# A change to a kernel

A Trainium2 kernel in Tile. Each change is traced through the code before it is run; then its result is given, and at the end why.

## The inputs

From the reference program:

~~~python
D_MODEL = 1024
BATCH = 1
SEQ = 512
DEPTH = 1
DEC_BATCH = 1
DEC_SEQ = 64
PAST_LEN = 256
CHUNK = 64
ML_HEADS = 4
ML_DHEAD = D_MODEL // ML_HEADS
ML_WIDTH = ML_HEADS * ML_DHEAD
CONV_W = 4
ATT_HEADS = 16
ATT_DHEAD = D_MODEL // ATT_HEADS
ATT_WIDTH = ATT_HEADS * ATT_DHEAD
BAND_CHUNKS = 8
MAX_REL = 128
D_FF = ((8 * D_MODEL) // 3 + 127) // 128 * 128
ALPHA = (2.0 * DEPTH) ** 0.25
BETA = (8.0 * DEPTH) ** -0.25
LN_EPS = 1e-5
NEG_INF = -1e30
SEG_SIZES = (ML_WIDTH,) * 4 + (ML_HEADS,) * 2 + (ATT_WIDTH,) * 3 + (D_MODEL,) * 2
SPLIT_IDX = [int(s) for s in np.cumsum(SEG_SIZES)[:-1]]
IN_WIDTH = int(sum(SEG_SIZES))
kernel_name = 'hybrid_streaming_mlstm_bandattn_step'
~~~

The reference program's inputs, by name, type and shape:

~~~text
x_prompt: float32 [1, 512, 1024]
x_sample: float32 [1, 64, 1024]
state_ml_conv: float32 [1, 1, 3, 2048]
state_ml_C: float32 [1, 1, 4, 256, 256]
state_ml_n: float32 [1, 1, 4, 256]
state_ml_m: float32 [1, 1, 4]
cache_att_k: float32 [1, 1, 256, 16, 64]
cache_att_v: float32 [1, 1, 256, 16, 64]
w_in: float32 [1, 1024, 9224]
b_ml_i: float32 [1, 4]
b_ml_f: float32 [1, 4]
ml_conv_w: float32 [1, 4, 2048]
ml_conv_b: float32 [1, 2048]
ml_norm_g: float32 [1, 1024]
att_rel_bias: float32 [1, 16, 257]
w_ml_proj: float32 [1, 1024, 1024]
w_att_proj: float32 [1, 1024, 1024]
w_out: float32 [1, 1024, 1024]
ffn1_w_gu: float32 [1, 1024, 5632]
ffn1_w_down: float32 [1, 2816, 1024]
ffn2_w_gu: float32 [1, 1024, 5632]
ffn2_w_down: float32 [1, 2816, 1024]
ln1_g: float32 [1, 1024]
ln1_b: float32 [1, 1024]
ln2_g: float32 [1, 1024]
ln2_b: float32 [1, 1024]
ln3_g: float32 [1, 1024]
ln3_b: float32 [1, 1024]
~~~

## The kernel

This version passes the check below. Parts that the changes do not touch are left out, as marked.

~~~python
import heapq
from collections import deque
from contextlib import ExitStack
import concourse.bass as bass
import concourse.tile as tile
from concourse import mybir
from concourse.masks import make_identity
from concourse._compat import with_exitstack
F32 = mybir.dt.float32
F32R = mybir.dt.float32r
I32 = mybir.dt.int32
AF = mybir.ActivationFunctionType
ALU = mybir.AluOpType
PSUM = bass.MemoryType.PSUM
P = 128
NP_ = 512
NS = 64
T = NP_ + NS
D = 1024
KT = D // P
FF = 2816
FT = FF // P
HALVES_ = ((0, 256), (256, 320)), ((0, 320), (320, 256))
BLOCK2, BLOCK3 = (0, 128), (0, 128, 192)
BLOCKS_ = (BLOCK2, BLOCK3), (BLOCK3, BLOCK2)
NPAST = 256
ALPHA = 2.0 ** 0.25
EPS = 1e-5
NEG = -1e30
C_LN = 0
# ... lines 31 to 35 left out
class Order:
    def __init__(self):
        self.now = 0.0
        self.heap = []
        self.seq = 0
        self.bg = deque()
        self.bg_t = 0.0
# ... lines 43 to 45 left out
    def pop(self):
        t, _, fn = heapq.heappop(self.heap)
        self.now = max(self.now, t)
        fn()
    def tick(self):
        while self.heap and self.heap[0][0] <= self.now:
            self.pop()
        while self.bg and self.bg_t <= self.now:
            self.bg_t = self.now + self.bg[0][0]
            if next(self.bg[0][1], self) is self:
                self.bg.popleft()
    def force(self, cond):
        while not cond():
            if self.heap:
                self.pop()
            elif next(self.bg[0][1], self) is self:
                self.bg.popleft()
    def drain(self):
        while self.heap:
            self.pop()
@with_exitstack
def tile_layer(ctx: ExitStack, tc: tile.TileContext, ins, outs):
    nc = tc.nc
    PE, ACT, DVE, POOL, SP = nc.tensor, nc.scalar, nc.vector, nc.gpsimd, nc.sync
    ctx.enter_context(tc.manual_schedule(engines={mybir.EngineType.PE}))
    od = Order()
    HALVES, BLOCKS = list(HALVES_[0]), list(BLOCKS_[0])
    later = od.later
    const = ctx.enter_context(tc.tile_pool(name="const", bufs=1))
    wpool = ctx.enter_context(tc.tile_pool(name="wpool", bufs=2))
    slots = ctx.enter_context(tc.tile_pool(name="slots", bufs=24))
    psum = ctx.enter_context(tc.tile_pool(name="psum", bufs=4, space=PSUM))
    uid = [0]
    def hot(off):
        def wrap(fn):
            def run(*a, **k):
                with tc.high_priority(offset=off):
                    return fn(*a, **k)
            return run
        return wrap
    def nm(s):
        uid[0] += 1
        return f"{s}_{uid[0]}"
    def slot(dt, pool=None, tag="s", **kw):
        return (pool or slots).tile([P, T], dt, tag=tag, name=nm(tag), **kw)
    def bank(tag="aux"):
        return psum.tile([P, 512], F32, tag=tag, name=nm(tag))
    def f(ap):
        return ap.bitcast(F32)
# ... lines 95 to 102 stand in the diff
        mm(ps, wh, xh, start, False)
        mm(ps, wh, xl, False, False)
        mm(ps, wl, xh, False, stop)
    def transpose(out, in_, idn):
        PE.transpose(out, in_, idn)
        od.now += 110
    def act(out, in_, func=AF.Copy, **kw):
        ACT.activation(out, in_, func, **kw)
    def tt(out, a, b, op, eng=None):
        return (eng or DVE).tensor_tensor(out, a, b, op=op)
    def stt(out, a, s, b, op0, op1):
        DVE.scalar_tensor_tensor(out=out, in0=a, scalar=s, in1=b, op0=op0, op1=op1)
    def ts(out, a, s1, s2, op0, op1=None, eng=None):
        kw = {} if op1 is None else {"op1": op1}
        (eng or DVE).tensor_scalar(out=out, in0=a, scalar1=s1, scalar2=s2, op0=op0, **kw)
    def pround(out, in_):
        ts(out, in_, 1.0, 0.0, ALU.mult, ALU.add, eng=POOL)
    NWB = 4
# ... lines 121 to 126 stand in the diff
    CPF = (4, 5, 6, 7)
# ... lines 128 to 134 stand in the diff
        while True:
            c = wst["conv"]
            if wst["dma"] < min(len(plan), c + 2):
                i = wst["dma"]
                raws[i] = wpool.tile([P, 1024], F32, tag="wr", name=nm("wr"), bufs=2)
                src = plan[i][1]
# ... lines 141 to 147 stand in the diff
                if plan[c][0] == "if":
                    r3 = raw[:, :n].rearrange("p (k c) -> p k c", c=64)
                    h3 = hi.rearrange("p (k c) -> p k c", c=P)
                    act(h3[:, :, 0:64], r3)
                    tt(h3[:, :, 64:128], r3, f(h3[:, :, 0:64]), ALU.subtract)
                    parts[c] = (hi, None)
                else:
                    lo = wpool.tile([P, 1024], F32R, tag="wl", name=nm("wl"), bufs=NWB)
                    step = n if plan[c][0] not in PIECES else 512
                    for a in range(0, n, step):
                        act(hi[:, a:a + step], raw[:, a:a + step])
                        tt(lo[:, a:a + step], raw[:, a:a + step], f(hi[:, a:a + step]), ALU.subtract,
                           POOL if plan[c][0] in ON_POOL else DVE)
                    parts[c] = (hi, lo)
                wst["conv"] += 1
                continue
            return
    def take(key):
        c = wst["taken"]
        assert plan[c][0] == key, (plan[c][0], key)
        wst["taken"] += 1
        if wst["conv"] <= c:
            pump(1)
        assert c in parts
        later(300, pump)
        return c
    def done(c):
        del parts[c]
        wst["done"] += 1
        later(50, pump)
    NORMAL = (((0,), (0,)), ((0,), (1,)))
# ... lines 179 to 183 left out
    class Act:
        def __init__(self, parts_=None):
            self.p = parts_ or []
            self.ready = None
        def get(self, k, hf):
            if self.ready is not None:
                od.force(lambda: (k, hf) in self.ready)
            return self.p[k]
    def gemm(tiles, xs, cbs, passes=NORMAL, tags=None):
        ids = {}
        pss = {}
        last = {}
        for p, (tl, _) in enumerate(passes):
            for t in tl:
                last[t] = p
        for p, (tl, hl) in enumerate(passes):
            nch = len(tiles[tl[0]])
            k0 = 0
            for c in range(nch):
                for t in tl:
                    if (t, c) not in ids:
                        ids[t, c] = take(tiles[t][c][0])
                nk = tiles[tl[0]][c][1]
                for i in range(nk):
                    k = k0 + i
                    ww = slice(i * P, (i + 1) * P)
                    st, sp = k == 0, c == nch - 1 and i == nk - 1
                    for t in tl:
                        wh, wl = parts[ids[t, c]]
                        for hf in hl:
                            if (t, hf) not in pss:
                                pss[t, hf] = bank(tags[t] if tags else "mm")
                            xh, xl = xs.get(k, hf)
                            o = pss[t, hf][:, :HALVES[hf][1]]
                            mm(o, wh[:, ww], hs(xh, hf), st, False)
                            mm(o, wh[:, ww], hs(xl, hf), False, sp and wl is None)
                            if wl is not None:
                                mm(o, wl[:, ww], hs(xh, hf), False, sp)
                            od.tick()
                for t in tl:
                    if last[t] == p:
                        done(ids[t, c])
                k0 += nk
            for t in tl:
                for hf in hl:
                    cbs[t](hf, pss[t, hf][:, :HALVES[hf][1]])
    def one(key):
# ... lines 231 to 240 stand in the diff
    def plan_in(cols_):
        for c in cols_:
            plan.append((("in", c), w_in[c]))
    plan_ffn(1)
    plan_in((48, 40, 32))
    plan.append(("if", ins["w_if"]))
    for j in range(1, KT):
        plan_in((48 + j, 40 + j, 32 + j))
    plan_in(range(64, 72))
    plan += [(("ap", j), ins["w_ap"][j]) for j in range(KT)]
    for h in range(4):
        plan_in((8 + 2 * h, 9 + 2 * h, 2 * h, 2 * h + 1, 24 + 2 * h, 25 + 2 * h, 16 + 2 * h, 17 + 2 * h))
    plan_in(range(56, 64))
# ... lines 254 to 270 stand in the diff
        load_x(0, k0)
        SP.dma_start(w0[:, 1, ww], ins["w_gu1"][FT, :, ww])
    for k0 in range(0, KT, 2):
        load_x(1, k0)
    cols = const.tile([P, NCOL], F32, name="cols")
    SP.dma_start(cols, ins["cols"])
    one_ = const.tile([P, P], F32, name="one")
    POOL.memset(one_, 1.0)
    ident = const.tile([P, P], F32, name="ident")
    make_identity(nc, ident)
    ones_r = const.tile([P, P], F32R, name="ones_r")
    act(ones_r, one_, scale=1.0 / P)
    mhalf = const.tile([P, 8], F32, name="mhalf")
    POOL.memset(mhalf, -0.5)
    ones_d = const.tile([P, P], F32, name="ones_d")
    POOL.memset(ones_d, 1.0 / D)
    onec = const.tile([P, 1], F32, name="onec")
    POOL.memset(onec, 1.0 / D)
    def ccol(i):
        return cols[:, i:i + 1]
    idle = bank()
    for _ in range(WARM):
# ... lines 293 to 300 stand in the diff
            hi, lo = parts[c]
            act(hi[:, ww], w0[:, c, ww])
            tt(lo[:, ww], w0[:, c, ww], f(hi)[:, ww], ALU.subtract)
            if c < 2:
                split_x(0, k0 + c)
    for k in range(KT):
        split_x(1, k)
    first.close()
    def rsqrt_cols(pool, v, n, tag):
# ... lines 310 to 317 stand in the diff
            self.d = {}
            self.d0 = None
            self.out = Act([None] * KT)
            self.out.ready = set()
            self.prepared = set()
        def cb(self, j):
            return lambda hf, ps: self.collect(j, hf, ps)
        def half(self, j, hf):
            if j not in self.d:
                self.d[j] = slot(F32)
            return hs(self.d[j], hf)
        def residual(self, j, hf):
            dh = self.half(j, hf)
            xh, xl = self.xs.p[j]
            stt(dh, hs(f(xh), hf), self.scale, hs(self.c0, hf), ALU.mult, ALU.subtract)
            stt(dh, hs(f(xl), hf), self.scale, dh, ALU.mult, ALU.add)
            self.prepared.add((j, hf))
        def collect(self, j, hf, ps):
            dh = self.half(j, hf)
            if j == 0:
                xh, xl = self.xs.p[j]
                stt(dh, hs(f(xh), hf), self.scale, ps, ALU.mult, ALU.add)
                stt(dh, hs(f(xl), hf), self.scale, dh, ALU.mult, ALU.add)
                self.prepared.add((j, hf))
                later(2380, lambda: self.shift(hf, dh))
            else:
                od.force(lambda: (j, hf) in self.prepared)
                with tc.high_priority(offset=HOT):
                    tt(dh, ps, dh, ALU.add)
                    self.moments(j, hf, dh)
                if j < KT - 1:
                    self.residual(j + 1, hf)
        def shift(self, hf, dh):
            if self.d0 is None:
                self.d0 = slot(F32R)
            n = HALVES[hf][1]
            cp = bank()
            dr = hs(self.d0, hf)
            act(dr, dh)
            mm(cp[:, :n], ones_r, dr, True, True)
            act(hs(self.c0, hf), cp[:, :n])
            tt(dh, dh, hs(self.c0, hf), ALU.subtract)
            act(hs(self.s1, hf), dh)
            act(hs(self.s2, hf), dh, AF.Square)
            self.residual(1, hf)
        def moments(self, j, hf, dh):
            s1, s2 = hs(self.s1, hf), hs(self.s2, hf)
            sq = self.lp.tile([P, 320], F32, tag="sq", name=nm("sq"), bufs=2)[:, :HALVES[hf][1]]
            act(sq, dh, AF.Square)
            tt(s1, s1, dh, ALU.add)
            tt(s2, s2, sq, ALU.add)
            if j == KT - 1:
                later(L_STATS, lambda: self.stats(hf))
        def sums(self, hf, st, q, s):
            for i, t0 in enumerate(BLOCKS[hf]):
                c = 3 * q + i
                mm(st[:, c:c + 1], s[:, t0:t0 + P], onec, True, True)
        def stats(self, hf):
            lp = self.lp
            s1, s2 = hs(self.s1, hf), hs(self.s2, hf)
            n, nb = HALVES[hf][1], len(BLOCKS[hf])
            st, bc = bank(), bank()[:, :n]
            self.sums(hf, st, 0, s1)
            mm(bc, ones_d, s1, True, True)
            self.sums(hf, st, 1, s2)
            with tc.high_priority(offset=HOT):
                var = lp.tile([P, 3], F32, tag="var", name=nm("var"), bufs=2)[:, :nb]
                m2 = lp.tile([P, 3], F32, tag="m2", name=nm("m2"), bufs=2)[:, :nb]
                act(m2, st[:, 0:nb], AF.Square)
                stt(var, st[:, 3:3 + nb], self.eps, m2, ALU.add, ALU.subtract)
                rs, power = rsqrt_cols(lp, var, nb, f"rs{hf}")
                dg = lp.tile([P, 320], F32, tag="sq", name=nm("dg"), bufs=2)[:, :n]
                tt(dg[:, 0:2 * P].rearrange("p (b c) -> p b c", c=P), ident.unsqueeze(1).to_broadcast([P, 2, P]),
                   rs[:, 0:2].unsqueeze(2).to_broadcast([P, 2, P]), ALU.mult)
                if nb == 3:
                    ts(dg[:, 2 * P:], ident[:, 64:], rs[:, 2:3], None, ALU.mult)
            later(L_MEAN, lambda: self.centre(hf, bc, power))
            later(L_SPREAD, lambda: self.spread(hf, dg))
        def centre(self, hf, bc, power):
            mb = hs(self.c0, hf)
            act(mb, bc)
            with tc.issue_after(power.ins):
                for j in range(KT):
                    dh = hs(self.d[j], hf)
                    tt(dh, dh, mb, ALU.subtract, POOL if j in (CPF if self.final is not None and hf else CP) else DVE)
        def spread(self, hf, dg):
            rb = bank()[:, :HALVES[hf][1]]
            mm(rb, one_, dg, True, True)
            for j in range(KT):
                later(860 * j, lambda j=j: self.apply(j, hf, rb))
        def apply(self, j, hf, rb):
            if (j, 1) not in self.prepared:
                later(300, lambda: self.apply(j, hf, rb))
                return
            t0, n = HALVES[hf]
            dh = hs(self.d[j], hf)
            g = ccol(C_LN + self.gi * 16 + j)
            b_ = ccol(C_LN + self.gi * 16 + 8 + j)
            stt(dh, dh, g, rb, ALU.mult, ALU.mult)
            if self.final is None:
# ... lines 418 to 425 stand in the diff
                SP.dma_start(self.final[:, j, t0:t0 + n], dh)
            else:
                if j % 2 == 0:
                    self.pair = slot(F32)[:, :2 * n].rearrange("p (a c) -> p a c", a=2)
                act(self.pair[:, j % 2, :], dh, AF.Identity, bias=b_)
                if j % 2:
                    SP.dma_start(self.final[:, j - 1:j + 1, t0:t0 + n], self.pair)
        def close(self):
            if self.final is None:
                od.force(lambda: len(self.out.ready) == 2 * KT)
# ... lines 436 to 480 stand in the diff
    mr = gp.tile([64, T + 66], F32R, name="mr")
    sel = gp.tile([64, 4], F32R, name="sel")
    scol = gp.tile([4, 8], F32, name="scol")
    tcol = gp.tile([P, 5, 12], F32, name="tcol")
    tstack = ExitStack()
    tp = tstack.enter_context(tc.tile_pool(name="gtmp", bufs=1, side="right", reuse_waits="tile"))
    rows = tp.tile([P, T], F32, name="rows")
    mw = tp.tile([64, T + 66], F32, name="mw")
    mrow, wd = mw[0:4, 0:T], mw[0:4, T:]
    li, fx, t2, t3 = (tp.tile([4, T], F32, name=s) for s in ("li", "fx", "t2", "t3"))
    t1 = rows[0:4, :]
    z4 = gp.tile([4, 1], F32, name="z4")
    SP.dma_start(scol[:, 0:4], ins["gcol"])
    POOL.memset(z4, 0.0)
    POOL.memset(rows, 0.0)
    POOL.memset(mw, 0.0)
    tt(sel, ident[0:64, 0:4], ident[0:64, 32:36], ALU.add)
    POOL.memset(tcol[:, 4, :], 1.0)
    gdone, behind = [], []
    vf0, kf0, qf0 = (slot(F32, tp, t) for t in ("vf0", "kf0", "qf0"))
    def gate_cb(hf, ps):
        for dst, tmp, p0, bc in ((li, t1, 0, 0), (fx, t2, 32, 1)):
            act(hs(dst, hf), ps[p0:p0 + 4])
            act(hs(tmp, hf), ps[64 + p0:64 + p0 + 4])
            stt(hs(dst, hf), hs(dst, hf), scol[:, bc:bc + 1], hs(tmp, hf), ALU.add, ALU.add)
    def gate_rows():
        with tc.issue_after(behind[-1].ins):
            stt(t1, fx, -1.0, fx, ALU.mult, ALU.max)
        yield None
        yield act(t1, t1, AF.Exp, scale=-1.0)
        yield ts(t2, t1, 2.0, None, ALU.add)
        for a in range(0, T, 144):
            yield DVE.reciprocal(t2[:, a:a + 144], t2[:, a:a + 144])
        yield tt(t1, t1, t2, ALU.mult)
        yield tt(t2, t1, t1, ALU.mult)
        yield ts(t3, t2, 1.0 / 15, None, ALU.mult)
        for c in (13, 11, 9, 7, 5, 3):
            yield stt(t3, t3, 1.0 / c, t2, ALU.add, ALU.mult)
        yield stt(t3, t3, 1.0, t1, ALU.add, ALU.mult)
        yield ts(t3, t3, 2.0, None, ALU.mult)
        yield stt(t3, fx, 0.0, t3, ALU.min, ALU.subtract)
        bcum, arow, mt = t2, t1, t3
        for a, b in ((0, NP_), (NP_, T)):
            yield DVE.tensor_tensor_scan(out=bcum[:, a:b], data0=z4.to_broadcast([4, b - a]), data1=t3[:, a:b], initial=0.0,
                                         op0=ALU.add, op1=ALU.add)
        yield tt(arow, li, bcum, ALU.subtract)
        yield DVE.tensor_tensor_scan(out=mrow[:, :NP_], data0=z4.to_broadcast([4, NP_]), data1=arow[:, :NP_], initial=0.0,
                                     op0=ALU.add, op1=ALU.max)
        yield DVE.tensor_tensor_scan(out=mrow[:, NP_:], data0=z4.to_broadcast([4, NS]), data1=arow[:, NP_:],
                                     initial=scol[:, 2:3], op0=ALU.add, op1=ALU.max)
        yield tt(mt, bcum, mrow, ALU.add)
        SP.dma_start(outs["m"][:, 0:1], mt[:, NP_ - 1:NP_])
        SP.dma_start(outs["m"][:, 1:2], mt[:, T - 1:T])
        for i, (a, b) in enumerate(((0, NP_), (NP_, T))):
            ts(scol[:, 4 + i:5 + i], mrow[:, b - 1:b], -1.0, None, ALU.mult)
            yield act(rows[32:36, a:b], arow[:, a:b], AF.Exp, bias=scol[:, 4 + i:5 + i])
        yield act(rows[64:68, :], mt, AF.Exp, scale=-1.0)
        yield act(wd[:, 0:64], mrow[:, NP_:], AF.Exp, bias=scol[:, 2:3], scale=-1.0)
        yield act(wd[:, 64:65], mrow[:, T - 1:T], AF.Exp, bias=scol[:, 2:3], scale=-1.0)
        yield act(mr, mw)
        yield tt(mr[32:36, :], mw[0:4, :], f(mr[0:4, :]), ALU.subtract)
        for _ in range(6):
            yield None
        for b in range(5):
            w = min(P, T - b * P)
            ps = bank()
# ... lines 547 to 558 left out
    def out_cb(t, key, j):
        def cb(hf, ps):
            act(hs(t, hf), ps)
            if hf == 1:
                SP.dma_start(outs[key][:, j, :], t)
        return cb
    def att_qkv(j):
        ap_ = apool[0]
        st = {}
        def bias():
# ... lines 569 to 585 left out
        def v_tr():
            for b0, nb in ((0, 4), (4, 1)):
# ... lines 588 to 593 left out
                hi = vc[:w, b0:b0 + nb, :, 0:64].rearrange("p b e c -> p (b e) c")
                lo = vc[:w, b0:b0 + nb, :, 64:128].rearrange("p b e c -> p (b e) c")
# ... lines 596 to 637 left out
    def att_core(j, st):
# ... lines 639 to 643 left out
        def softmax(sc, mx, w, then):
# ... lines 645 to 647 left out
            def scale():
# ... lines 649 to 681 left out
        def values(e):
# ... lines 683 to 687 left out
            tmp = ap_.tile([P, 512], F32, tag="sc", name=nm("tmp"), bufs=6)[0:64, :]
# ... lines 689 to 732 left out
    opool.append(ostack.enter_context(tc.tile_pool(name="op", bufs=8, reuse_waits="tile")))
    apool[0] = astack.enter_context(tc.tile_pool(name="att", bufs=1, reuse_waits="tile"))
# ... lines 735 to 740 left out
    for j in range(KT):
# ... lines 742 to 744 left out
        if j == 3:
            od.drain()
            astack.close()
            ospool = tc.tile_pool(name="os", bufs=16, reuse_waits="tile")
# ... lines 749 to 751 left out
            def os_split():
                for o_ in OT:
                    hi, lo = slot(F32R, osp, "os"), slot(F32R, osp, "os")
# ... lines 755 to 772 left out
    hp = hstack.enter_context(tc.tile_pool(name="hp", bufs=8, reuse_waits="tile"))
    HF = []
    mstack = ExitStack()
    mp = mstack.enter_context(tc.tile_pool(name="ml", bufs=1, reuse_waits="tile"))
# ... lines 777 to 790 left out
    def conv_start(ct):
        R = mp.tile([P, LR], F32, tag="R", name=nm("R"))
        def cb(hf, ps):
            if hf == 0:
                POOL.memset(R[:, 0:3], 0.0)
                POOL.tensor_copy(R[:, 515:518], cols[:, C_HIST + 3 * ct:C_HIST + 3 * ct + 3])
                act(R[:, 3:259], ps)
            else:
                act(R[:, 259:515], ps[:, :256])
                act(R[:, 518:582], ps[:, 256:320])
                POOL.tensor_copy(conv_st[:, ct, 0:3], R[:, 512:515])
                POOL.tensor_copy(conv_st[:, ct, 3:6], R[:, 579:582])
        return R, cb
    def conv_rest(R, ct, scale, tail=None):
# ... lines 805 to 811 left out
        hi, lo = slot(F32R, mp, "qk", bufs=8), slot(F32R, mp, "qk", bufs=8)
# ... lines 813 to 830 left out
    def ml_qkov(h, early):
# ... lines 832 to 835 left out
        for e in range(2):
            ct = 8 + 2 * h + e
            R, cb = conv_start(ct)
            gemm(one(("in", ct)), H, [cb])
            kf, hi, lo = conv_rest(R, ct, 1.0 / 16)
            st["k"].append((hi, lo))
            ce = slice(e * P, (e + 1) * P)
            def k_sink(b0, nb, w, v4, ce=ce):
                for b in range(nb):
                    ws = tcol[:w, b0 + b, 4 + h:5 + h]
# ... lines 846 to 849 left out
        for e in range(2):
            ct = 2 * h + e
            R, cb = conv_start(ct)
            gemm(one(("in", ct)), H, [cb])
            _, hi, lo = conv_rest(R, ct, 1.0, qtail[:, e, :])
# ... lines 855 to 923 left out
    def ml_late(h, st):
        W, (ch, cl), (kwh, kwl), wdb, qs_ = st["W"], st["C"], st["kw"], st["wdb"], st["qs"]
        hf_ = mp.tile([P, 5, 258], F32, tag="hf", name=nm("hf"))
        mv = mp.tile([P, 5, 2], F32, tag="mv", name=nm("mv"))
        dn = mp.tile([P, 5, 2], F32, tag="dn", name=nm("dn"))
# ... lines 929 to 959 left out
        def norm():
# ... lines 961 to 969 left out
            rs, _ = rsqrt_cols(mp, var, 5, "mrs")
# ... lines 971 to 976 left out
        def back(e):
# ... lines 978 to 983 left out
            tt(og[:, :NP_], pt, og[:, :NP_], ALU.mult)
            tt(og[:, NP_:], pt2[:, :NS], og[:, NP_:], ALU.mult)
            HF.append(og)
# ... lines 987 to 1001 left out
    mg = Act()
    sg = {}
    pend = []
    for j in range(2):
        gemm(one(("in", 56 + j)), H, [lambda hf, ps, j=j: pend.append((j, hf, ps))])
    od.drain()
    SP.dma_start(outs["conv"], conv_st)
    mstack.close()
    rstack = ExitStack()
    mgp = rstack.enter_context(tc.tile_pool(name="mg", bufs=16, side="right", reuse_waits="tile"))
    hts = ExitStack()
    htp = hts.enter_context(tc.tile_pool(name="ht", bufs=16, side="right", reuse_waits="tile"))
    gmp = hts.enter_context(tc.tile_pool(name="gm", bufs=8, reuse_waits="tile"))
    for j in range(2):
        sg[j] = slot(F32, gmp, "sg")
    for j, hf, ps in pend:
        act(hs(sg[j], hf), ps, AF.Sigmoid)
    HT = Act()
    def ht_split():
        for o in HF:
            hi, lo = slot(F32R, htp, "H"), slot(F32R, htp, "H")
            act(hi, o)
            yield tt(lo, o, f(hi), ALU.subtract)
            HT.p.append((hi, lo))
    od.bg.append((1300, ht_split()))
    for j in range(2, KT):
        s = sg[j] = slot(F32, gmp, "sg")
        gemm(one(("in", 56 + j)), H, [lambda hf, ps, s=s: act(hs(s, hf), ps, AF.Sigmoid)])
    od.force(lambda: len(HT.p) == KT)
    def mp_cb(j):
        def cb(hf, ps):
            s, m = hs(sg[j], hf), hs(matt[j], hf)
            tt(s, s, ps, ALU.mult)
            tt(m, m, s, ALU.add, POOL)
            if len(mg.p) <= j:
                mg.p.append((slot(F32R, mgp, "mg"), slot(F32R, mgp, "mg")))
            hi, lo = mg.p[j]
            act(hs(hi, hf), m)
            tt(hs(lo, hf), m, hs(f(hi), hf), ALU.subtract)
        return cb
    for j in range(KT):
        gemm(one(("mp", j)), HT, [mp_cb(j)])
# ... lines 1044 to 1056 stand in the diff
def kernel(**inputs):
    import numpy as np
    import concourse.bacc as bacc
    from concourse.bass_utils import run_bass_kernel_spmd
    a = {k: np.asarray(v) for k, v in inputs.items()}
    def wtiles(w):
        k, n = w.shape
        return np.ascontiguousarray(w.reshape(k // P, P, n // P, P).transpose(2, 1, 0, 3)).reshape(n // P, P, k)
    def colvec(v):
        return v.reshape(-1, P).T
    x = np.concatenate([a["x_prompt"][0], a["x_sample"][0]], axis=0)
    w_in = a["w_in"][0]
    w_if = np.zeros((P, KT, 64), np.float32)
    w_if[:, :, 0:4] = w_in[:, 4096:4100].reshape(KT, P, 4).transpose(1, 0, 2)
    w_if[:, :, 32:36] = w_in[:, 4100:4104].reshape(KT, P, 4).transpose(1, 0, 2)
    cols = np.zeros((P, NCOL), np.float32)
    for i in range(3):
        cols[:, C_LN + 16 * i:C_LN + 16 * i + 8] = colvec(a[f"ln{i + 1}_g"][0])
        cols[:, C_LN + 16 * i + 8:C_LN + 16 * i + 16] = colvec(a[f"ln{i + 1}_b"][0])
# ... lines 1076 to 1088 left out
    arrays = {
        "xT": np.ascontiguousarray(x.T.reshape(KT, P, T).transpose(1, 0, 2)),
# ... lines 1091 to 1097 left out
        "w_if": w_if.reshape(P, KT * 64),
# ... lines 1099 to 1102 left out
        "kpastT": np.ascontiguousarray(
            a["cache_att_k"][0, 0].reshape(NPAST, D).T.reshape(KT, P, NPAST).transpose(1, 0, 2)),
# ... lines 1105 to 1108 left out
    feed, ins = {}, {}
    for k, v in arrays.items():
        feed[f"in_{k}"] = v
        ins[k] = nc.dram_tensor(f"in_{k}", v.shape, mybir.dt.from_np(v.dtype), kind="ExternalInput").ap()
    outs = {k: nc.dram_tensor(f"out_{k}", s, F32, kind="ExternalOutput").ap() for k, s in _OUTS}
    with tile.TileContext(nc) as tc:
        tile_layer(tc, ins, outs)
    r = run_bass_kernel_spmd(nc, [feed], core_ids=[0]).results[0]
    o = {k: np.asarray(r[f"out_{k}"]) for k, _ in _OUTS}
    def tokens(z):
        return z.transpose(2, 1, 0).reshape(T, D)
    y, kk, vv = tokens(o["y"]), tokens(o["k"]), tokens(o["v"])
    conv = o["conv"].transpose(2, 1, 0).reshape(2, 3, 2 * D)
# ... lines 1122 to 1131 left out
~~~

## The check

Each version is built for the chip and then run in the instruction-level simulator with its race detector on. The run must end, and the outputs must be finite and agree with the reference within bounds. A version can fail by a data race, a semaphore race, a deadlock, NaN or inf, wrong values, a read of memory that it has not written, or a refusal by the build. The simulator fills memory that was never written with NaN and refuses most reads of bytes that still belong to an earlier tile. Tile gives a tile its slot at its first write; tiles of one tag take their slots in the order in which the code first writes them, while other ready work may be reordered; a deadlock over slots is found when the kernel is built. The race detector takes semaphore waits and drains, with what follows from them, as order. Queue order serves between TensorE's matmuls and transposes, except in the row-tile case below; on another engine it does not order a compute instruction's write after an earlier compute instruction's read, whatever the distance. It also counts as data races, when nothing orders them, two engines on one PSUM bank and 32-partition quadrant, reads included; two matmuls from different row tiles of one tiling mode into one bank and quadrant; and two Pool instructions in which different Q7 cores both read or both write the same 16 partitions, the cores being counted from each operand's start partition. A wait on an engine's compute instruction covers its earlier compute instructions. Most reads of SBUF or PSUM bytes last written under another tensor's name are refused, padding included.

## Change 1, to the kernel above

~~~diff
--- before.py
+++ after.py
@@ -95,8 +95,8 @@
     def hs(t, hf):
         t0, n = HALVES[hf]
         return t[:, t0:t0 + n]
-    def mm(out, lhsT, rhs, start, stop):
-        PE.matmul(out, lhsT, rhs, start=start, stop=stop)
+    def mm(out, lhsT, rhs, start, stop, **kw):
+        PE.matmul(out, lhsT, rhs, start=start, stop=stop, **kw)
         n, m = rhs.free_size(), lhsT.free_size()
         od.now += max(n / 2.4, m * 0.83) + 2 if lhsT.dtype == F32R else max(n / 0.6, m * 1.7)
     def mm3(ps, wh, wl, xh, xl, start, stop):
@@ -121,6 +121,8 @@
     HOT = 300
     WARM = 8
     LAST = {1: 6, 2: 6}
+    CL = {1: 2, 2: 3}
+    NX = 10
     PIECES = {("gu2", 0, 0), ("gu2", 0, 1), ("gu2", 1, 0), ("gu2", 1, 1), ("in", 48), ("in", 40), ("in", 32)}
     ON_POOL = {("gu2", 0, 0), ("gu2", 1, 0)}
     CP = (6, 7)
@@ -128,7 +130,7 @@
     GR = 450
     L_MEAN, L_STATS, L_SPREAD = 300, 1440, 4920
     plan = []
-    wst = {"dma": 0, "conv": 0, "taken": 0, "done": 0, "pool": False}
+    wst = {"dma": 0, "conv": 0, "taken": 0, "done": 0, "stop": 0}
     raws, parts = {}, {}
     @hot(30)
     def pump(limit=2):
@@ -141,7 +143,7 @@
                 SP.dma_start(raws[i][:, :src.shape[1]], src)
                 wst["dma"] += 1
                 continue
-            if c < len(plan) and c < wst["taken"] + limit and c < wst["done"] + NWB:
+            if c < wst["stop"] and c < wst["taken"] + limit and c < wst["done"] + NWB:
                 raw = raws.pop(c)
                 n = plan[c][1].shape[1]
                 hi = wpool.tile([P, 1024], F32R, tag="wh", name=nm("wh"), bufs=NWB)
@@ -231,10 +233,12 @@
         return [[(key, KT)]]
     w_in = ins["w_in"]
     DC = ((0, 8), (8, 8), (16, 6))
+    stops = []
     def plan_ffn(n):
-        for j in range(FT):
+        for j in range(CL[n]):
             for e in range(2):
                 plan.append(((f"gu{n}", j, e), ins[f"w_gu{n}"][e * FT + j]))
+        stops.append(len(plan))
         for j in (*range(KT), *range(LAST[n], KT)):
             for c, (k0, nk) in enumerate(DC):
                 plan.append(((f"dn{n}", j, c), ins[f"w_dn{n}"][j][:, k0 * P:(k0 + nk) * P]))
@@ -254,17 +258,20 @@
     plan += [(("mp", j), ins["w_mp"][j]) for j in range(KT)]
     plan += [(("o", j), ins["w_o"][j]) for j in range(KT)]
     plan_ffn(2)
+    stops.append(len(plan))
+    wst["stop"] = stops[0]
     X = Act([(slot(F32R), slot(F32R)) for _ in range(KT)])
     first = ExitStack()
     fpool = first.enter_context(tc.tile_pool(name="first", bufs=1, side="right", reuse_waits="tile"))
     w0 = fpool.tile([P, 3, 1024], F32, name="w0")
-    xr = [fpool.tile([P, KT, n], F32, name=f"xr{hf}") for hf, (_, n) in enumerate(HALVES)]
+    xr = [slot(F32) for _ in range(KT)]
     for c in range(3):
         parts[c] = tuple(wpool.tile([P, 1024], F32R, tag=t, name=nm(t), bufs=NWB) for t in ("wh", "wl"))
     wst["dma"] = wst["conv"] = 3
     def load_x(hf, k0):
         t0, n = HALVES[hf]
-        SP.dma_start(xr[hf][:, k0:k0 + 2, :], ins["xT"][:, k0:k0 + 2, t0:t0 + n])
+        for k in (k0, k0 + 1):
+            SP.dma_start(xr[k][:, t0:t0 + n], ins["xT"][:, k, t0:t0 + n])
     for k0 in range(0, KT, 2):
         ww = slice(k0 * P, (k0 + 2) * P)
         SP.dma_start(w0[:, 0:3:2, ww], ins["w_gu1"][0:2, :, ww].rearrange("c p n -> p c n"))
@@ -293,8 +300,8 @@
         PE.matmul(idle[:, 0:P], one_, one_, start=True, stop=True)
     def split_x(hf, k):
         hi, lo = X.p[k]
-        act(hs(hi, hf), xr[hf][:, k, :])
-        tt(hs(lo, hf), xr[hf][:, k, :], hs(f(hi), hf), ALU.subtract)
+        act(hs(hi, hf), hs(xr[k], hf))
+        tt(hs(lo, hf), hs(xr[k], hf), hs(f(hi), hf), ALU.subtract)
     for k0 in range(0, KT, 2):
         ww = slice(k0 * P, (k0 + 2) * P)
         for c in (0, 1, 2):
@@ -310,8 +317,8 @@
         y = pool.tile([P, n], F32, tag=tag, name=nm(tag))
         return y, POOL.tensor_tensor(y, v, mhalf[:, :n], op=ALU.pow)
     class Norm:
-        def __init__(self, xs, scale, eps, gi, final=None):
-            self.xs, self.scale, self.eps, self.gi, self.final = xs, scale, eps, gi, final
+        def __init__(self, xs, scale, eps, gi, final=None, keep=False):
+            self.xs, self.scale, self.eps, self.gi, self.final, self.keep = xs, scale, eps, gi, final, keep
             self.stack = ExitStack()
             lp = self.lp = self.stack.enter_context(tc.tile_pool(name=nm("ln"), bufs=1, reuse_waits="tile"))
             self.c0, self.s1, self.s2 = slot(F32, lp, "c0"), slot(F32, lp, "s1"), slot(F32, lp, "s2")
@@ -418,8 +425,13 @@
                 if self.out.p[j] is None:
                     self.out.p[j] = (slot(F32R), slot(F32R))
                 hi, lo = self.out.p[j]
-                act(hs(hi, hf), dh, AF.Identity, bias=b_)
-                stt(hs(lo, hf), dh, b_, hs(f(hi), hf), ALU.add, ALU.subtract)
+                if self.keep:
+                    act(dh, dh, AF.Identity, bias=b_)
+                    act(hs(hi, hf), dh)
+                    tt(hs(lo, hf), dh, hs(f(hi), hf), ALU.subtract)
+                else:
+                    act(hs(hi, hf), dh, AF.Identity, bias=b_)
+                    stt(hs(lo, hf), dh, b_, hs(f(hi), hf), ALU.add, ALU.subtract)
                 self.out.ready.add((j, hf))
             elif hf == 0:
                 act(dh, dh, AF.Identity, bias=b_)
@@ -436,45 +448,213 @@
             else:
                 od.drain()
             self.stack.close()
-    def ffn(xs, n, gi, final=None, prev=None):
-        hh = Act()
-        wave = {}
-        with tc.tile_pool(name=nm("ff"), bufs=2 * FT, side="right", reuse_waits="tile") as fp:
-            gts = {}
+    HT_ = T // 2
+    class Combos:
+        def __init__(self, xs, raw, pool):
+            self.xs, self.raw, self.pool, self.n = xs, raw, pool, 0
+            self.b = {}
+        def tile(self):
+            self.n += 1
+            return slot(F32R, self.pool, "tx", bufs=NX) if self.n <= NX else slot(F32R)
+        def make(self, i):
+            k1, k2 = 4 + i, i
+            r1, r2 = self.raw[k1], self.raw[k2]
+            a, b = slice(0, HT_), slice(HT_, T)
+            (h1, l1), (h2, l2) = self.xs.p[k1], self.xs.p[k2]
+            d = self.b[i] = {"b11": (h1[:, a], l1[:, a]), "b21": (h2[:, a], l2[:, a]), "b22": (h2[:, b], l2[:, b])}
+            tmp = self.pool.tile([P, 2, HT_], F32, tag="tt", name=nm("tt"), bufs=1)
+            u, v = tmp[:, 0, :], tmp[:, 1, :]
+            def out(key, src, sign, hi, lo):
+                act(hi, src, scale=sign)
+                if sign > 0:
+                    tt(lo, src, f(hi), ALU.subtract)
+                else:
+                    stt(lo, src, sign, f(hi), ALU.mult, ALU.subtract)
+                d[key] = (hi, lo)
+            ha, la = self.tile(), self.tile()
+            tt(u, r1[:, b], r1[:, a], ALU.subtract)
+            tt(v, r2[:, b], r1[:, b], ALU.subtract)
+            out("t1", u, -1.0, ha[:, a], la[:, a])
+            out("t3", v, 1.0, ha[:, b], la[:, b])
+            hb, lb = self.tile(), self.tile()
+            tt(v, r2[:, b], u, ALU.subtract)
+            out("t2", v, -1.0, hb[:, a], lb[:, a])
+            tt(u, v, r2[:, a], ALU.subtract)
+            out("t4", u, 1.0, hb[:, b], lb[:, b])
+    class Units:
+        def __init__(self, n, j0, hr, pool, combos):
+            self.w, self.hr, self.pool, self.x = ins[f"w_gu{n}"], hr, pool, combos
+            self.raw, self.ws, self.p = {}, {}, {}
+            self.js = list(range(j0, FT))
+        def load(self, j):
+            if j >= FT:
+                return
+            w = self.raw[j] = self.pool.tile([P, 2048], F32, tag="wu", name=nm("wu"), bufs=2)
+            SP.dma_start(w[:, 0:1024], self.w[j])
+            SP.dma_start(w[:, 1024:2048], self.w[FT + j])
+        def parts(self, src, small=False):
+            n = 512 if small else 1024
+            if small:
+                hi, lo = (self.pool.tile([P, 512], F32R, tag=t, name=nm(t), bufs=1) for t in ("ah", "al"))
+            else:
+                hi, lo = (wpool.tile([P, 1024], F32R, tag=t, name=nm(t), bufs=NWB) for t in ("wh", "wl"))
+            act(hi, src)
+            tt(lo, src, f(hi), ALU.subtract)
+            return [(hi[:, a:a + 512], lo[:, a:a + 512]) for a in range(0, n, 512)]
+        @hot(30)
+        def prep(self, j, what):
+            if j >= FT:
+                return
+            w, p = self.raw[j], self.p.setdefault(j, {})
+            if what == "a":
+                p["a12"], p["a11"] = self.parts(w[:, 0:1024])
+            elif what == "s":
+                q = self.pool.tile([P, 2, 512], F32, tag="ws", name=nm("ws"), bufs=1)
+                r = self.pool.tile([P, 2, 512], F32, tag="wt", name=nm("wt"), bufs=1)
+                tt(q, w[:, 512:1536].rearrange("p (a c) -> p a c", c=512),
+                   w[:, 1536:2048].unsqueeze(1).to_broadcast([P, 2, 512]), ALU.add)
+                tt(r[:, 0, :], q[:, 1, :], w[:, 512:1024], ALU.add)
+                tt(r[:, 1, :], r[:, 0, :], w[:, 0:512], ALU.add)
+                self.ws[j] = q, r
+            elif what == "t":
+                p["s2"], p["s4"] = self.parts(self.ws[j][1].rearrange("p a c -> p (a c)"))
+            elif what == "u":
+                p["s3"], p["s1"] = self.parts(self.ws.pop(j)[0].rearrange("p a c -> p (a c)"))
+            else:
+                (p["a22"],) = self.parts(w[:, 1024:1536], True)
+                del self.raw[j]
+        def product(self, ps, j, wk, xk, start, last):
+            wh, wl = self.p[j].pop(wk)
+            for i in range(4):
+                ww = slice(i * P, (i + 1) * P)
+                xh, xl = self.x.b[i][xk]
+                for a, b, lst in ((wh, xh, False), (wh, xl, False), (wl, xh, i == 3)):
+                    mm(ps, a[:, ww], b, start and i == 0 and a is wh and b is xh, lst and last,
+                       skip_group_check=True)
+                od.tick()
+        def copy(self, ps, tag, bufs):
+            e = self.pool.tile([P, HT_], F32, tag=tag, name=nm(tag), bufs=bufs)
+            act(e, ps)
+            return e
+        def run(self, tail):
+            cur = None
+            for j in self.js + [None]:
+                new = None
+                if j is not None:
+                    new = dict(j=j, X=bank("mm")[:, :HT_], h=self.hr.tile([P, T], F32, tag="h", name=nm("h"), bufs=FT))
+                    self.product(new["X"], j, "a11", "b11", True, False)
+                    with tc.high_priority(offset=60):
+                        new["E1"] = self.copy(new["X"], "e1", 1)
+                if cur is not None:
+                    self.finish(cur, j, tail)
+                if j is None:
+                    return
+                h = new["h"]
+                Y = bank("mm")[:, :HT_]
+                self.product(Y, j, "a12", "b21", True, True)
+                with tc.high_priority(offset=60):
+                    tt(h[:, :HT_], Y, new["E1"], ALU.add)
+                    act(h[:, :HT_], h[:, :HT_], AF.Silu)
+                self.prep(j + 1, "a")
+                self.prep(j + 1, "s")
+                self.product(new["X"], j, "s2", "t2", False, False)
+                with tc.high_priority(offset=60):
+                    new["E2"] = self.copy(new["X"], "e2", 2)
+                self.prep(j + 1, "t")
+                Z = new["Z"] = bank("mm")[:, :HT_]
+                self.product(Z, j, "s1", "t1", True, False)
+                self.product(new["X"], j, "s3", "t3", False, False)
+                with tc.high_priority(offset=60):
+                    e3 = self.copy(new["X"], "e3", 1)
+                    c = new["c"] = self.pool.tile([P, HT_], F32, tag="c22", name=nm("c22"), bufs=2)
+                    stt(c, e3, -1.0, Z, ALU.mult, ALU.subtract)
+                self.prep(j + 1, "u")
+                cur = new
+        def finish(self, u, nxt, tail):
+            j, h = u["j"], u["h"]
+            self.product(u["X"], j, "a22", "t4", False, True)
+            with tc.high_priority(offset=60):
+                stt(h[:, :HT_], u["X"], -1.0, h[:, :HT_], ALU.mult, ALU.mult)
+            self.prep(j + 1, "b")
+            self.load(j + 3)
+            if nxt is None:
+                tail()
+            self.product(u["Z"], j, "s4", "b22", False, True)
+            with tc.high_priority(offset=60):
+                tt(h[:, HT_:], u["Z"], u["E2"], ALU.add)
+                act(h[:, HT_:], h[:, HT_:], AF.Silu)
+                tt(h[:, HT_:], h[:, HT_:], u["c"], ALU.mult)
+            self.hr_done(j, h)
+    class Hidden(Act):
+        def __init__(self, raw, pools):
+            super().__init__()
+            self.raw, self.pools = raw, pools
+        def upto(self, k):
+            while len(self.p) <= min(k, FT - 1):
+                j = len(self.p)
+                pool, tag = self.pools[j >= FT // 2]
+                hi, lo = (pool.tile([P, T], F32R, tag=tag, name=nm(tag), bufs=FT) for _ in range(2))
+                act(hi, self.raw[j])
+                tt(lo, self.raw[j], f(hi), ALU.subtract)
+                self.p.append((hi, lo))
+        def get(self, k, hf):
+            self.upto(k + 4)
+            return self.p[k]
+    def ffn(xs, n, gi, raw, final=None, prev=None):
+        hh = {}
+        with tc.tile_pool(name=nm("hr"), bufs=FT, side="right", reuse_waits="tile") as hr:
             def gate_cb(j):
                 def cb(hf, ps):
-                    gts[j, hf] = fp.tile([P, 320], F32, tag="gt", name=nm("gt"), bufs=2)[:, :HALVES[hf][1]]
-                    act(gts[j, hf], ps, AF.Silu)
+                    if j not in hh:
+                        hh[j] = hr.tile([P, T], F32, tag="h", name=nm("h"), bufs=FT)
+                    act(hs(hh[j], hf), ps, AF.Silu)
                 return cb
             def up_cb(j):
-                def cb(hf, ps):
-                    gt = gts[j, hf]
-                    if len(hh.p) <= j:
-                        hh.p.append((slot(F32R, fp, "h"), slot(F32R, fp, "h")))
-                    hi, lo = hh.p[j]
-                    tt(gt, gt, ps, ALU.mult)
-                    act(hs(hi, hf), gt)
-                    tt(hs(lo, hf), gt, hs(f(hi), hf), ALU.subtract)
-                return cb
+                return lambda hf, ps: tt(hs(hh[j], hf), hs(hh[j], hf), ps, ALU.mult)
             def key(j, e):
                 return [((f"gu{n}", j, e), KT)]
             if prev is None:
                 gemm([key(0, 0), key(0, 1), key(1, 0)], xs, [gate_cb(0), up_cb(0), gate_cb(1)], WAVE3,
                      ["mm", "mm", "aux"])
-                gemm([key(1, 1)], xs, [up_cb(1)])
             else:
                 gemm([key(0, 0), key(0, 1), key(1, 0), key(1, 1)], xs, [gate_cb(0), up_cb(0), gate_cb(1), up_cb(1)], WAVE4)
                 prev.close()
-            for j in range(2, FT):
-                gemm([key(j, 0)], xs, [gate_cb(j)])
-                gemm([key(j, 1)], xs, [up_cb(j)])
+            with tc.tile_pool(name=nm("sx"), bufs=1, side="right", reuse_waits="tile") as sx:
+                combos = Combos(xs, raw, sx)
+                un = Units(n, CL[n], hr, sx, combos)
+                un.hr_done = hh.__setitem__
+                j0 = CL[n]
+                un.load(j0)
+                un.load(j0 + 1)
+                combos.make(0)
+                un.prep(j0, "a")
+                rest = [(1, 1)] if prev is None else [(2, 0), (2, 1)]
+                for c, (j, e) in enumerate(rest):
+                    gemm([key(j, e)], xs, [up_cb(j) if e else gate_cb(j)])
+                    if c == 0:
+                        combos.make(1)
+                        combos.make(2)
+                        combos.make(3)
+                        un.prep(j0, "s")
+                        un.prep(j0, "t")
+                un.prep(j0, "u")
+                un.prep(j0, "b")
+                un.load(j0 + 2)
+                def tail():
+                    stops.pop(0)
+                    wst["stop"] = stops[0]
+                    pump(2)
+                un.run(tail)
             if final is not None:
                 HALVES[:], BLOCKS[:] = HALVES_[1], BLOCKS_[1]
-            ln = Norm(xs, 2.0 * ALPHA, 4.0 * EPS, gi, final)
-            for j, hl in [(j, (0, 1)) for j in range(LAST[n])] + [(j, (hf,)) for hf in (0, 1) for j in range(LAST[n], KT)]:
-                gemm([[((f"dn{n}", j, c), nk) for c, (_, nk) in enumerate(DC)]], hh, [ln.cb(j)], (((0,), hl),))
+            with tc.tile_pool(name=nm("hc"), bufs=FT, side="right", reuse_waits="tile") as hc:
+                hp_ = Hidden(hh, ((hc, "hc"), (hr, "h")))
+                hp_.upto(5)
+                ln = Norm(xs, 2.0 * ALPHA, 4.0 * EPS, gi, final)
+                for j, hl in [(j, (0, 1)) for j in range(LAST[n])] + [(j, (hf,)) for hf in (0, 1) for j in range(LAST[n], KT)]:
+                    gemm([[((f"dn{n}", j, c), nk) for c, (_, nk) in enumerate(DC)]], hp_, [ln.cb(j)], (((0,), hl),))
         return ln
-    ln1 = ffn(X, 1, 0)
+    ln1 = ffn(X, 1, 0, xr)
     H = ln1.out
     gstack = ExitStack()
     gp = gstack.enter_context(tc.tile_pool(name="gate", bufs=1, side="right", reuse_waits="tile"))
@@ -1044,13 +1224,13 @@
     hts.close()
     hstack.close()
     gate_close = gstack.close
-    ln2 = Norm(H, ALPHA, EPS, 1)
+    ln2 = Norm(H, ALPHA, EPS, 1, keep=True)
     for j in range(5):
         gemm(one(("o", j)), mg, [ln2.cb(j)])
     gemm([[(("o", j), KT)] for j in (5, 6, 7)], mg, [ln2.cb(j) for j in (5, 6, 7)], SKEW3, ["mm", "mm", "aux"])
     rstack.close()
     gate_close()
-    ln3 = ffn(ln2.out, 2, 2, outs["y"], ln2)
+    ln3 = ffn(ln2.out, 2, 2, ln2.d, outs["y"], ln2)
     ln3.close()
 _OUTS = (("y", (P, KT, T)), ("conv", (P, 16, 6)), ("pC", (4, P, 2, 258)), ("sC", (4, P, 2, 258)), ("m", (4, 2)),
          ("k", (P, KT, T)), ("v", (P, KT, T)))
~~~

### Trace

1. Diff in order.
 - `mm` gains `**kw`. New constants `CL`, `NX`.
 - `pump` stops at `wst["stop"]`; `plan_ffn` lists only `CL[n]` gate/up pairs.
 - `xr` moves from the `first` pool to eight `slots` tiles; `load_x` and `split_x` follow.
 - `Norm` gains `keep`, with an in-place biased `dh`.
 - New `Combos` (tags `tx`, `tt`, slots), `Units` (tags `wu`, `ah`, `al`, `ws`, `wt`, `e1`, `e2`, `e3`, `c22`, `h`, shared `wh`/`wl`, `mm` banks) and `Hidden` (tags `hc`, `h`).
 - `ffn` is rebuilt on pools `hr`, `sx`, `hc`; its callers pass `raw`.

2. Slots at the start. Do eight `xr` tiles fit? X takes 16 and xr takes 8, which is 24 of 24. `Combos` makes 16 tiles: ten in `tx`, six in slots. make(0) and make(1) use eight `tx`; make(2) uses two `tx` and two slots; make(3) uses four slots. xr[0], xr[4], xr[1] and xr[5] have had their last reads before make(2)'s slot tiles. After make(2), xr[2] and xr[6] follow, giving exactly six from the free pool.

3. Raw data for the second ffn. `keep` writes `act(dh, dh, AF.Identity, bias=b_)` and then splits it. The WAVE4 gemm calls `xs.get` for every k and half, forcing each `ready` entry, so both halves of `ln2.d[k]` are written before `combos.make(0)` is traced. d (8) plus out (16) is again 24 while H is released by `residual`. The bytes come from slots, so `prev.close()` does not take them.

4. Algebra. The blocks are gate k0–3 = a12, gate k4–7 = a11, up k0–3 = a22, up k4–7 = a21. `q` is (a11+a21, a22+a21), and `r` is (a11+a21+a22, that plus a12). With the up row negated, these are S3, -S1, -S2, S4. `t1` and `t2` carry -1, `t3` and `t4` carry +1, which restores S1T1, S2T2, S3T3. X ends as minus the up half, and `stt(h, X, -1.0, h, mult, mult)` flips it. Z+E2 is the second gate half, and `c` = -(e3+Z) is the second up half. The values are right.

5. PSUM. `start` is true only for i=0, wh against xh, in `a11`, `a12` and `s1`; later products add. Does reading X mid-group hurt? The Trainium skill's PSUM page allows a synchronised read inside a group, and engine reads do not change the written bits. Each tile has its own bank. During `finish`, cur X, cur Z and new X are live, three of four `mm` banks; Y makes four only if a release is late, and that still fits. Each `stt` or `tt` has at most one PSUM input.

6. Weight tiles. In a middle trip j=10, t(10) waits for `s4`, u(10) for `s1`/`s3`, a(11) and t(11) are written: four of NWB=4. u(11) comes after product `s3`, when u(10) is released. `wu`: after b(j) deletes raw[j], load(j+2) or the later load(j+3) finds a slot of two. `ah`/`al` are rewritten after the `a22` product that reads them. `stops` is [4, end of gu2, end of plan]; `tail` advances it before the dn chunks are taken. These close.

7. Space in bytes with `sx` open: slots 24×2304 = 55296, wpool 40960, hr 22×2304 = 50688. sx is tx 23040, tt 2304, wu 16384, ah/al 4096, ws 4096, wt 4096, e1 1152, e2 2304, e3 1152, c22 2304, together 60928. The sum is 207872. The passing code's ffn held 55296+40960+103936 plus ln tiles 6912+2560 = 209664 plus constants within about 212,800, so constants are at most about 3,200. Then 207872 plus about 3,200 is about 211,100, which fits. With `hc` open, 101376 replaces 103936, which is less.

8. `Hidden`: can 22+22 slots carry the split? `pool, tag = self.pools[j >= FT // 2]`, FT//2 = 11. `hr` tag `h` has `bufs=FT` = 22, and all 22 raw tiles, j = 0 to 21, are live when the split starts, including hh[0] and hh[1] from `gate_cb`. So `h` has 0 free.
 - j=0: hi and lo in `hc`; raw 0 is released by `tt(lo, self.raw[j], f(hi), ALU.subtract)`. `h` has 1 free.
 - j=10: `hc` holds 22 of 22; `h` has 11 free.
 - j=11: hi and lo take two of `h`, leaving 9; raw 11 is then released, giving 10.
 - j=15: 7 free before it, 5 during, 6 after.
 - j=20: 2 free before it; hi and lo take both; raw 20 is released, giving 1.
 - j=21: 1 free. hi takes it. `h` now holds hi/lo of 11 to 20 (20 tiles), raw 21, and hi 21: 22 of 22. lo 21 needs a 23rd.

9. Can any of those 22 leave first? raw 21 is read by the very `tt` that writes lo 21, so its release waits for that write. hi/lo 11 to 20 are read by every dn gemm through j=7, since each gemm walks k = 0 to 21. `upto(k + 4)` reaches 21 at k=17 of the first dn gemm, and k=21's low pass `hs(xl, hf)` needs lo 21. PE order puts the later dn gemms behind it. `hc` tiles are equally held, and belong to another tag anyway. The wait is circular.

10. Could lazy slot-taking or reordering help? A slot is taken at first write, but all of a tag's first writes keep code order, and the peak of 45 tiles (44 split plus one raw) against 44 slots does not depend on timing. The first-half tiles cannot be dropped, because the second dn gemm rereads them.

11. Forecast: the slot accounting of `h` is one short, certain on every schedule, and is met when the build allocates slots in the first ffn. Nothing earlier in steps 2 to 7 stops the build. The expected failure is a deadlock over slots: lo of hidden tile 21 waits on raw 21, which is freed only by writing lo 21.

Verdict before the run: it deadlocks (chance of passing: 4 in 100).

### Result

The version deadlocked.

~~~text
DeadlockException: Deadlock detected!
Tile h_514_3253 (needed by I-3255, InstTensorTensor from kernel.py::112) is waiting for a slot of tag 'h' of pool 'hr_32' (bufs=22); all of that tag's slots are held by h_440_2891, h_487_3140, h_488_3141, h_489_3150, h_490_3151, h_494_3166, h_495_3167, h_496_3176, h_497_3177, h_498_3186, h_499_3187, h_500_3196, h_501_3197, h_502_3206, h_503_3207, h_504_3216, h_505_3217, h_506_3226, h_507_3227, h_508_3236, h_509_3237, h_513_3252.
Tile wh_525_3370 (needed by I-3372, InstActivation from kernel.py::110) is waiting for a slot of tag 'wh' of pool 'wpool' (bufs=4); all of that tag's slots are held by wh_473_3074, wh_491_3157, wh_510_3243, wh_517_3295.
Tile wr_527_3374 (needed by I-3375, InstDMACopy from kernel.py::143) is waiting for a slot of tag 'wr' of pool 'wpool' (bufs=2); all of that tag's slots are held by wr_512_3247, wr_519_3299.
If the tiles on a line above must be live at the same time, raise bufs= for their tag or give some of them another tag.
  line 1294, in kernel: with tile.TileContext(nc) as tc:
~~~

## Trying a fix

Steps 8 and 9 found it: h_514 is lo 21, h_440 raw 21, h_513 hi 21, and the other twenty holders hi/lo 11 to 20. The wh and wr waits follow. One more slot is needed; hc opens after sx closes, so it belongs there.

~~~diff
--- before.py
+++ after.py
@@ -593,6 +593,6 @@
             while len(self.p) <= min(k, FT - 1):
                 j = len(self.p)
-                pool, tag = self.pools[j >= FT // 2]
-                hi, lo = (pool.tile([P, T], F32R, tag=tag, name=nm(tag), bufs=FT) for _ in range(2))
+                hi, lo = (pool.tile([P, T], F32R, tag=tag, name=nm(tag), bufs=n)
+                          for pool, tag, n in (self.pools[2 * j + e > FT] for e in range(2)))
                 act(hi, self.raw[j])
                 tt(lo, self.raw[j], f(hi), ALU.subtract)
@@ -649,5 +649,5 @@
                 HALVES[:], BLOCKS[:] = HALVES_[1], BLOCKS_[1]
             with tc.tile_pool(name=nm("hc"), bufs=FT, side="right", reuse_waits="tile") as hc:
-                hp_ = Hidden(hh, ((hc, "hc"), (hr, "h")))
+                hp_ = Hidden(hh, ((hc, "hc", FT + 1), (hr, "h", FT)))
                 hp_.upto(5)
                 ln = Norm(xs, 2.0 * ALPHA, 4.0 * EPS, gi, final)
~~~

`hc` takes hi and lo of 0 to 10 plus hi 11, 23 tiles. `h` has 11 free after lo 11 and the release of raw 11, and 2 free before tile 21, enough for its pair. The added 2304 bytes stay below the 2560 that the removed `gt` tiles held beside `Norm`. The second ffn, its `keep` data and the combined products have not been reached by the build; a hidden fault there is the main risk. Chance of passing: 73 in 100.

The patched version passed the check.

The run confirms that 23 slots in `hc` and 22 in `h` carry the split in both `ffn` calls, and that nothing hidden behind it fails; it was not run on a chip. The patch cures the fault for the check and keeps the change whole, for 2304 bytes per partition while `hc` is open. The forecast's "the combined products have not been reached by the build" is false for the first `ffn`: they precede the split there.

## Why change 1 failed

A tile takes its slot at its first write and gives it back after its last use, and the checker looks for a slot cycle when the kernel is built. Splitting one live tile into two needs both new slots while the source still holds its own. Before the change, the product stood in tag `gt`, apart from the 44 slots of `fp`'s tag `h` that took exactly the 44 `hi` and `lo` tiles, so no source competed with its own split.

On a chip. The build stops while the instructions are being ordered, so no program exists and nothing reaches a chip.

The trace in hindsight. Step 8 decided it, with 22 - j slots free before each j from 11 on, and step 9 closed the ways out; both hold. Step 3 rested on left-out lines, since `WAVE4` is not printed. The patched version keeps the algebra, the PSUM groups and the `keep` path, so its pass settles the doubts of steps 3 to 5 as far as the simulator goes. It also bears out the space total of step 7 with `hc` open and 2304 bytes larger.

To carry over. When a change splits each raw tile into two under the tag that holds the raw tiles, each raw tile is released by its own split, and the split tiles all stay live, count that tag's slots at the last split: its two new tiles must fit while the last raw tile is still live, so the slots needed are one above the final count of split tiles. A tile placed under another tag counts against that tag instead.
